# A change to a kernel

A Trainium2 kernel in raw Bass. Each change is traced through the code before it is run; then its result is given, and at the end why.

## The inputs

From the reference program:

~~~python
D_MODEL = 1024
BATCH = 1
SEQ = 512
DEPTH = 2
DEC_BATCH = 8
DEC_SEQ = 8
PAST_LEN = 256
PAGE_SIZE = 128
N_META = 16
N_EVEN = (DEPTH + 1) // 2
N_ODD = DEPTH // 2
A_HEAD_DIM = 64
A_HEADS = (D_MODEL // 2) // A_HEAD_DIM
A_KV_HEADS = 2
IDX_HEADS = 4
IDX_DIM = 64
TOPK_MAX = 256
META_BONUS = 1e30
Q_BLOCK = 128
ROPE_THETA = 500000.0
ROPE_FRAC = 4
DN_DK = 128
DN_DV = 128
DN_HEADS = (D_MODEL // 2) // DN_DV
CONV_W = 4
HG_DK = 128
HG_HEADS = D_MODEL // HG_DK
HG_DV = D_MODEL // HG_HEADS
CHUNK = 64
D_FF = 4 * D_MODEL
A_Q_W = A_HEADS * A_HEAD_DIM
A_KV_W = A_KV_HEADS * A_HEAD_DIM
IDX_Q_W = IDX_HEADS * IDX_DIM
DN_QK_W = DN_HEADS * DN_DK
DN_V_W = DN_HEADS * DN_DV
CONV_DIM = 2 * DN_QK_W + DN_V_W
EVEN_SPLITS = (A_Q_W, A_KV_W, A_KV_W, IDX_Q_W, IDX_DIM, IDX_HEADS, CONV_DIM, DN_HEADS, DN_HEADS, DN_V_W)
EVEN_IN = A_Q_W + 2 * A_KV_W + IDX_Q_W + IDX_DIM + IDX_HEADS + CONV_DIM + 2 * DN_HEADS + DN_V_W
EVEN_OUT = A_Q_W + DN_V_W
HG_F = HG_HEADS * HG_DK
~~~

The reference program's inputs, by name, type and shape:

~~~text
x_prompt: float32 [1, 512, 1024]
x_sample: float32 [8, 8, 1024]
cache_k: float32 [1, 20, 128, 2, 64]
cache_v: float32 [1, 20, 128, 2, 64]
cache_ik: float32 [1, 20, 128, 64]
state_conv: float32 [1, 8, 3, 1536]
state_delta: float32 [1, 8, 4, 128, 128]
state_hgrn: float32 [1, 8, 8, 128, 128]
page_table: int32 [8, 2]
meta: float32 [16, 1024]
ln_mix: float32 [2, 1024]
ln_ffn: float32 [2, 1024]
ln_final: float32 [1024]
w_in_e: float32 [1, 1024, 3148]
w_out_e: float32 [1, 1024, 1024]
dn_conv: float32 [1, 4, 1536]
dn_a_log: float32 [1, 4]
dn_dt_bias: float32 [1, 4]
dn_norm: float32 [1, 128]
w_in_o: float32 [1, 1024, 4096]
w_out_o: float32 [1, 1024, 1024]
hg_lb: float32 [2, 1024]
hg_norm: float32 [1, 128]
w_up: float32 [2, 1024, 4096]
w_down: float32 [2, 4096, 1024]
~~~

## The kernel

This version passes the check below. Parts that the changes do not touch are left out, as marked.

~~~python
from contextlib import ExitStack
import numpy as np
import concourse.bass as bass
from concourse import mybir
F32 = mybir.dt.float32
F32R = mybir.dt.float32r
I32 = mybir.dt.int32
ALU = mybir.AluOpType
ACT = mybir.ActivationFunctionType
AX = mybir.AxisListType
P = 128
D = 1024
KT = D // P
NS, QS = 8, 8
SAMP = NS * QS
META = 16
HEAD = SAMP + META
SEQ = 512
T = HEAD + SEQ
HALF = T // 2
NT = 1 + SEQ // P
# ... lines 22 to 29 left out
HGH = 8
CONV_W = 4
NSEG = NS + 1
EPS = 1e-6
NEG = -3.0e38
K_PROMPT = SEQ // 4 - META
# ... lines 36 to 48 left out
HC = 64
def constant_table():
# ... lines 51 to 60 left out
    parts["rotT"] = rot.T
    pos = np.concatenate([PAST + np.tile(np.arange(QS), NS), np.arange(META + SEQ)]).astype(np.float32)
    inv = (np.float32(500000.0) ** (-np.arange(half, dtype=np.float32) / np.float32(half))).astype(np.float32)
    ang = (pos[None, :] * inv[:, None]).astype(np.float32).astype(np.float64)
    cos, sin = np.ones((P, T)), np.zeros((P, T))
# ... lines 66 to 70 left out
    seg = np.full(P, -1)
    seg[:SAMP] = np.arange(SAMP) // QS
    seg[SAMP:HEAD] = NS
    same = (seg[:, None] == seg[None, :]) & (seg[:, None] >= 0)
# ... lines 75 to 79 left out
    sm = np.zeros((P, NSEG))
    sm[np.arange(HEAD), seg[:HEAD]] = 1
    parts["seg"] = sm
# ... lines 83 to 99 left out
    keep = np.ones((P, T))
    keep[:, 0:SAMP:QS] = 0
    keep[:, SAMP] = 0
    keep[:, HEAD::HC] = 0
# ... lines 104 to 111 left out
def hybrid_step(nc, x, consts, keep, at, w, wsmall, vecs, stconv, sdelta, shgrn, kvpages, ptab,
                y, krows, vrows, ikrows, convo_p, convo_s, delta_p, delta_s, hgrn_p, hgrn_s):
    ctx = ExitStack()
    with ctx:
# ... lines 116 to 119 left out
        ps = ctx.enter_context(nc.psum_tensor("ps", [P, 8, 512], F32))
# ... lines 121 to 124 left out
        NSPLIT, NX = 2 * 2 * KT * P, KT * T
        x_lo, hid, _, wsp, x_hi = overlay(("x_lo", [P, KT, T], F32R), ("hid", [P, 2, GROUP, T], F32R),
                                          ("gap", [P, NARENA - NX - NSPLIT - 2 * GROUP * T], F32),
                                          ("wsp", [P, 2, 2, KT * P], F32R), ("x_hi", [P, KT, T], F32R))
        xn = sb("xn", [P, KT, T])
        arena = sb("arena", [P, NARENA])
        h = sb("h", [P, KT, T])
# ... lines 132 to 134 left out
        sq = sb("sq", [P, 2, T])
        rn = sb("rn", [P, T])
# ... lines 137 to 140 left out
        def C(name):
            a, n = at[name]
            return cst[:, a:a + n]
# ... lines 144 to 159 left out
        proj = region(0, 24, T)
        M = 24 * T
        NSCR = 6816
        ct2 = region(M + NSCR, 2, T)
# ... lines 164 to 166 left out
        def sg(name):
            if name not in S:
                S[name] = sem(name)
            return S[name]
# ... lines 171 to 200 left out
        def act_square(n, k):
# ... lines 202 to 210 left out
            nc.scalar.activation(sq[:, k % 2, :], h[:, k, :], ACT.Square).then_inc(sg("norm_sq"), 1)
        def add_squares(eng, n):
            for k in range(1, KT - 1):
                c = (KT - 2) * n + k
                eng.wait_ge(sg("norm_sq"), KT * n + k + 1)
                if k == 1:
                    if n:
                        eng.wait_ge(sg("x_f"), KT * n)
                    eng.tensor_tensor(rn[:, :], sq[:, 0, :], sq[:, 1, :], ALU.add).then_inc(sg("norm_add"), 1)
                else:
                    eng.wait_ge(sg("norm_add"), c - 1)
                    eng.tensor_tensor(rn[:, :], rn[:, :], sq[:, k % 2, :], ALU.add).then_inc(sg("norm_add"), 1)
        def act_norm(n):
            nc.scalar.wait_ge(sg("norm_mm"), n + 1)
            act_root(rn[:, :], ps[:, 6:8, 0:HALF], 1.0 / D, C("eps"), "norm_ln", "norm_rt")
# ... lines 226 to 233 left out
        def pe_norm(n):
# ... lines 235 to 237 left out
            for last, v in enumerate((rn[:, :], sq[:, 1, :])):
                if last:
                    nc.tensor.wait_ge(sg("norm_sq"), KT * (n + 1))
                for e in range(2):
                    mm = nc.tensor.matmul(ps[:, 6 + e, 0:HALF], C("ones"), v[:, e * HALF:(e + 1) * HALF],
                                          start=(not last), stop=bool(last))
            mm.then_inc(sg("norm_mm"), 1)
        def dve_norm(n, dst):
            nc.vector.wait_ge(sg("norm_rt"), n + 1)
            for k in range(KT + 1):
                if k < KT:
                    ins = nc.vector.scalar_tensor_tensor(out=dst[:, k, :], in0=h[:, k, :],
                                                         scalar=vec[:, V_LN + 8 * n + k:V_LN + 8 * n + k + 1],
                                                         in1=rn[:, :], op0=ALU.mult, op1=ALU.mult)
# ... lines 252 to 254 left out
        def act_x_hi(src, k, ready, n):
            nc.scalar.wait_ge(sg(ready), n)
            nc.scalar.activation(x_hi[:, k, :], src[:, k, :], ACT.Copy).then_inc(sg("x_hi"), 1)
# ... lines 258 to 265 left out
        def act_w_hi(base, per, i, j):
# ... lines 267 to 269 left out
            nc.scalar.activation(wsp[:, j % 2, 0, :], ring[:, j % SLOTS, :], ACT.Copy).then_inc(w_hi, 1)
# ... lines 271 to 346 left out
        def act_ffn(n, u0, more=True):
            def step(i, last, squares=False):
                for j in range(STEP):
                    if j < STEP - 2 or not last:
                        act_w_hi(u0, STEP, i, j + 2)
                    if j < GROUP:
                        nc.scalar.wait_ge(sg("hid_sq"), 4 * GROUP * n + GROUP * i + j + 1)
                        nc.scalar.activation(hid[:, 0, j, :], sq[:, j % 2, :], ACT.Copy).then_inc(sg("hid_hi"), 1)
# ... lines 355 to 388 left out
        xn0 = region(M, KT, T)
        wsm = region(M + KT * T, KT, SMALL)
        def G(n):
            return gates[:, n, :].rearrange("p (t h) -> p t h", t=NT)
        def bct(v):
            return v.rearrange("p (o h) -> p o h", o=1).to_broadcast([P, NT, 4])
# ... lines 395 to 408 left out
        def act_small():
# ... lines 410 to 416 left out
            nc.scalar.activation(G(G_B), G(G_B), ACT.Ln, bias=C("one")).then_inc(sg("gate_act"), 1)
        ROPED = list(range(IK0, 24))
        def pe_rope(n):
# ... lines 420 to 422 left out
            for e in range(2):
                mm = nc.tensor.matmul(ps[:, 4 + e, 0:HALF], C("rotT"), proj[:, ROPED[n], e * HALF:(e + 1) * HALF],
                                      start=True, stop=True)
            mm.then_inc(sg("rope_mm"), 1)
        def pool_rope():
            for n, m in enumerate(ROPED):
                nc.gpsimd.wait_ge(sg("rope_mm"), n + 1)
                nc.gpsimd.tensor_tensor(proj[:, m, :], proj[:, m, :], C("cos"), ALU.mult).then_inc(sg("rope_c"), 1)
        def dve_rope(n, link):
            m = ROPED[n]
            nc.vector.wait_ge(sg("rope_mm"), n + 1)
            link(nc.vector.tensor_tensor(pairs(sq[:, n % 2, :]), ps[:, 4:6, 0:HALF], pairs(C("sin")), ALU.mult),
# ... lines 435 to 457 left out
        def act_tap(m):
            nc.scalar.wait_ge(bank_free, CONV_AT + m + 3)
            nc.scalar.activation(ct2[:, m % 2, SAMP:T], proj[:, m, SAMP:T], ACT.Copy, scale=tap(m, 3))\
                .then_inc(sg("conv_t"), 1)
        def dve_conv(m, link):
            nc.vector.wait_ge(sg("conv_t"), m + 1)
            for j in (2, 1, 0):
                d = 3 - j
                link(nc.vector.scalar_tensor_tensor(out=ct2[:, m % 2, SAMP + d:T], in0=proj[:, m, SAMP:T - d],
                                                    scalar=tap(m, j), in1=ct2[:, m % 2, SAMP + d:T],
                                                    op0=ALU.mult, op1=ALU.add))
            link(nc.vector.tensor_copy(ctail[:, m, :], proj[:, m, T - 3:T]), "conv_p")
# ... lines 470 to 473 left out
        l2r = [rn[:, :], ct2[:, 0, :]]
        def act_l2_squares(pair):
# ... lines 476 to 478 left out
            for n in (2 * pair, 2 * pair + 1):
                if n >= 2:
                    nc.scalar.wait_ge(sg("l2_mm"), n - 1)
                nc.scalar.activation(sq[:, n % 2, :], proj[:, n, :], ACT.Square).then_inc(sg("l2_sq"), 1)
        def act_l2_roots(pair):
            for n in (2 * pair, 2 * pair + 1):
# ... lines 485 to 487 left out
                sc_, b = (float(P), C("eps128")) if n < 4 else (1.0, C("eps"))
                act_root(l2r[n % 2], ps[:, 4 + 2 * (n % 2):6 + 2 * (n % 2), 0:HALF], sc_, b, "l2_ln", "l2_rt")
        def pe_l2(pair):
            if pair == 0:
                nc.tensor.wait_ge(sg("idx_rel"), IDX_HEADS * (NT - 1))
            for n in (2 * pair, 2 * pair + 1):
# ... lines 494 to 496 left out
                for e in range(2):
                    mm = nc.tensor.matmul(ps[:, 4 + 2 * (n % 2) + e, 0:HALF], C("ones"),
# ... lines 499 to 509 left out
        at_s = [region(GD + 5120, 4, P)] + [in_xn(4 * T + 512 * e) for e in range(4)]
        st = region(16 * T, 4, NS * P)
# ... lines 512 to 514 left out
        XL = [region(M + 6144, 4, P), rn[:, 0:512].rearrange("p (h c) -> p h c", h=4)]
# ... lines 516 to 518 left out
        egl = sb("egl", [P, NT, 4, NSEG])
# ... lines 520 to 525 left out
        def nseg(t):
            return NSEG if t == 0 else 1
        def pe_gdn_prep():
# ... lines 529 to 531 left out
            for t in range(NT):
# ... lines 533 to 537 left out
                nc.tensor.matmul(ps[0:R, 4, 0:4], C("cum" + v)[0:R, 0:R], g, start=True, stop=True)
                nc.tensor.matmul(ps[0:R, 4, 4:8], C("rest" + v)[0:R, 0:R], g, start=True, stop=True)
                ends = C("seg")[0:R, :] if t == 0 else C("one")[0:R, :]
                for hd in range(DNH):
                    mm = nc.tensor.matmul(ps[:, 4, 16 + NSEG * hd:16 + NSEG * hd + nseg(t)],
                                          g[:, hd:hd + 1].to_broadcast([R, P]), ends, start=True, stop=True)
# ... lines 544 to 547 left out
                for hd in range(DNH):
                    mm = nc.tensor.matmul(bank(5, P, R)[:, hd], g[:, hd:hd + 1].to_broadcast([R, P]),
                                          C("cum" + v)[0:R, 0:R], start=True, stop=True)
# ... lines 551 to 555 left out
                for hd in range(DNH):
                    nc.tensor.matmul(bank(6, R, R)[:, hd], kT(hd, t), qT(hd, t), start=True, stop=True)
                    nc.tensor.matmul(bank(7, R, R)[:, hd], kT(hd, t), kT(hd, t), start=True, stop=True)
                    mm = nc.tensor.transpose(bank(0, R)[:, hd], kT(hd, t), C("ident"))
                mm.then_inc(sg("gd_c"), 1)
        def dve_gdn_prep(link):
            nc.vector.wait_ge(sg("conv_out"), 32)
            for t in range(NT):
# ... lines 564 to 567 left out
                for hd in range(DNH):
                    ins = nc.vector.scalar_tensor_tensor(out=dec[e][0:R, hd, 0:R], in0=bank(5, R, R)[:, hd],
                                                         scalar=gcol[0:R, t, hd:hd + 1],
                                                         in1=C("decm" + v)[0:R, 0:R], op0=ALU.subtract, op1=ALU.add)
# ... lines 572 to 586 left out
        def act_gdn_prep():
            for t in range(NT):
# ... lines 589 to 591 left out
                nc.scalar.activation(egl[:, t, :, 0:nseg(t)],
                                     ps[:, 4, 16:16 + 4 * NSEG].rearrange("p (h s) -> p h s", h=4)[:, :, 0:nseg(t)],
# ... lines 594 to 600 left out
                for hd in range(DNH):
                    ins = nc.scalar.activation(kd[t][0:R, hd, :], bank(0, R)[:, hd], ACT.Copy,
# ... lines 603 to 606 left out
        def pool_inv():
            for n, (l, t) in enumerate(INV):
# ... lines 609 to 615 left out
                m = C(f"lev{l}")[0:R, 0:R].rearrange("p (o c) -> p o c", o=1).to_broadcast([R, 4, R])
                nc.gpsimd.tensor_tensor(XL[n % 2][0:R, :, 0:R], X[t][0:R, :, 0:R], m, ALU.mult)\
                    .then_inc(sg("inv_xl"), 1)
        def pe_inv():
            nc.tensor.wait_ge(sg("l2_rt"), 8)
            nc.tensor.wait_ge(sg("gd_kd"), NT)
            for n in range(len(INV) + 1):
                if n < len(INV):
# ... lines 624 to 634 left out
                    else:
                        if n >= 2:
                            nc.tensor.wait_ge(sg("inv_used"), n - 1)
                        for hd in range(DNH):
                            mm = nc.tensor.transpose(bank(2 + 2 * (n % 2), R, R)[:, hd], XL[n % 2][0:R, hd, 0:R],
                                                     C("ident")[0:R, 0:R])
# ... lines 641 to 655 left out
        def act_inv():
            nc.scalar.wait_ge(sg("gd_qk"), NT)
            for n, (l, t) in enumerate(INV):
                R = ROWS[t]
                if l:
# ... lines 661 to 663 left out
                    nc.scalar.activation(P1[n % 2][0:R, :, 0:R], bank(n % 2, R, R), ACT.Copy)\
                        .then_inc(sg("inv_p1"), 1)
        def dve_inv(link):
            for n, (l, t) in enumerate(INV):
                R = ROWS[t]
                nc.vector.wait_ge(sg("inv_2"), n + 1)
                if l == 0:
                    i4 = C("ident")[0:R, 0:R].rearrange("p (o c) -> p o c", o=1).to_broadcast([R, 4, R])
# ... lines 672 to 688 left out
        vmask = region(M, NSEG, P)
        oT = region(M + 2560, 4, T)
        def pe_gdn_scan():
# ... lines 692 to 702 left out
            for hd in range(DNH):
                mm = nc.tensor.transpose(bank(1, HEAD)[:, hd], rT[:, hd, 0:HEAD], C("ident"))
            mm.then_inc(sg("sc_r"), 1)
            for t in range(NT):
                R = ROWS[t]
                if t:
                    for hd in range(DNH):
                        nc.tensor.matmul(bank(1, R)[:, hd], proj[:, 8 + hd, COL0[t]:COL0[t] + R], C("ident"),
# ... lines 711 to 744 left out
        def pool_gdn_scan():
            nc.gpsimd.wait_ge(sg("sc_vn"), 1)
            for hd in range(DNH):
                if hd:
                    nc.gpsimd.wait_ge(sg("sc_kvm"), hd)
                nc.gpsimd.tensor_tensor(vmask[0:HEAD], vnew[0:HEAD, hd:hd + 1, :].to_broadcast([HEAD, NSEG, P]),
                                        C("seg")[0:HEAD, :].rearrange("p (s o) -> p s o", o=1)
                                        .to_broadcast([HEAD, NSEG, P]), ALU.mult).then_inc(sg("sc_vm"), 1)
        def act_gdn_scan():
            for t in range(NT):
                R = ROWS[t]
                nc.scalar.wait_ge(sg("sc_r"), t + 1)
                nc.scalar.activation(rbuf[0:R], bank(1, R), ACT.Copy).then_inc(sg("sc_rb"), 1)
# ... lines 758 to 762 left out
                for hd in range(DNH):
                    ins = nc.scalar.activation(vnew[0:R, hd, :], bank(2, R)[:, hd], ACT.Copy,
# ... lines 765 to 797 left out
        def gate_norm(eng, nh, o, z, nv, tag, base_bank):
            if eng == "act":
                for n in range(nh):
# ... lines 801 to 804 left out
                    nc.scalar.activation(sq[:, n % 2, :], o["v"](n), ACT.Square).then_inc(sg(tag + "_sq"), 1)
# ... lines 806 to 808 left out
                    act_root(rn[:, :], ps[:, base_bank:base_bank + 2, 0:HALF], 1.0 / P, C("eps"), tag + "_ln",
# ... lines 810 to 814 left out
            if eng == "pe":
                for n in range(nh):
# ... lines 817 to 819 left out
                    for e in range(2):
                        mm = nc.tensor.matmul(ps[:, base_bank + e, 0:HALF], C("ones"),
# ... lines 822 to 824 left out
            for n in range(nh):
                nc.vector.wait_ge(sg(tag + "_rt"), n + 1)
                dlink(nc.vector.scalar_tensor_tensor(out=o["v"](n), in0=o["v"](n), scalar=vec[:, nv:nv + 1],
                                                     in1=rn[:, :], op0=ALU.mult, op1=ALU.mult), tag + "_x")
# ... lines 829 to 911 left out
        def dve_choose(i, link):
# ... lines 913 to 915 left out
            hide = C("causal") if t else C("newb")[v]
# ... lines 917 to 932 left out
            link(nc.vector.tensor_tensor_scan(c_, C("one")[v].to_broadcast([R, W - a]), e_, 0.0,
# ... lines 934 to 939 left out
            if t:
# ... lines 941 to 945 left out
                link(nc.vector.tensor_tensor(d, d, C("causal"), ALU.min), "chosen")
            else:
# ... lines 948 to 951 left out
                link(nc.vector.tensor_tensor(d, d, C("newb")[v], ALU.min), "chosen")
        def pe_expand(a):
# ... lines 954 to 957 left out
            nc.tensor.matmul(ps[:, 7, 0:PAST + HEAD], C("expand")[0:SAMP, P * a:P * (a + 1)], sbias[0:SAMP, :],
# ... lines 959 to 965 left out
        pT = [xflat[:, 4 * T + 640 * e:4 * T + 640 * (e + 1)].rearrange("p (u c) -> p u c", u=5) for e in range(2)]
        on = xflat[:, 4 * T + 1280:4 * T + 1792]
# ... lines 968 to 1016 left out
        def pe_turn(n):
# ... lines 1018 to 1022 left out
            for u, (K, c) in enumerate(key_tiles(it)):
                tb, tc = turned(it, u)
                mm = nc.tensor.transpose(ps[0:K, tb, tc:tc + P], lm[n % 2][:, c:c + K], C("ident"))
# ... lines 1026 to 1058 left out
        def pe_o_turn(n):
# ... lines 1060 to 1067 left out
            if ITEMS[n][0] == "p":
                for u in range(4):
                    mm = nc.tensor.transpose(ps[:, 7, P * u:P * (u + 1)], on[:, P * u:P * (u + 1)], C("ident"))
            else:
                mm = nc.tensor.transpose(ps[0:HD, 7, 0:P], on[:, 0:HD], C("ident"))
# ... lines 1073 to 1092 left out
        def dve_attention(link, choice):
            for n in range(len(ITEMS) + 2):
# ... lines 1095 to 1103 left out
                if n < len(ITEMS):
                    it = ITEMS[n]
                    W = width(it)
                    b = bias[it[1]] if it[0] == "p" else ebias[:, it[2], :] if it[0] == "s" else C("metab")
# ... lines 1108 to 1132 left out
                if n - 2 in DONE:
# ... lines 1134 to 1138 left out
                    if it[0] == "p":
                        rs = rsum[:, it[1] % 2, :]
                        link(nc.vector.reciprocal(rs, rs))
                        link(nc.vector.tensor_tensor(on.rearrange("p (h c) -> p h c", h=8),
                                                     ps[:, 6, :].rearrange("p (h c) -> p h c", h=8),
                                                     rs.rearrange("p (h o) -> p h o", o=1)
                                                     .to_broadcast([P, 8, HD]), ALU.mult), "o_ev")
# ... lines 1146 to 1149 left out
        def act_attention():
            for n in range(len(ITEMS) + 2):
# ... lines 1152 to 1163 left out
                if 1 <= n <= len(ITEMS):
# ... lines 1165 to 1171 left out
                    else:
                        u, N = (1, min(it[1], 3)) if it[0] == "p" else (0, 2)
                        nc.scalar.activation(pT[m % 2][:, u:u + N, :].rearrange("p u c -> p (u c)"),
                                             ps[:, 4, 0:P * N], ACT.Copy).then_inc(sg("pr_ev_a"), 1)
                if n - 1 in SAMPLE_AT:
                    act_scores(NT - 1, [SAMPLE_AT.index(n - 1)])
                if n - 2 in DONE:
                    it, d = ITEMS[n - 2], DONE.index(n - 2)
                    nc.scalar.wait_ge(sg("o_tr"), d + 1)
                    if it[0] == "p":
                        nc.scalar.activation(xn[:, 0:4, COL0[it[1]]:COL0[it[1]] + P],
                                             ps[:, 7, :].rearrange("p (u c) -> p u c", u=4), ACT.Copy)\
                            .then_inc(sg("mix_a"), 1)
                        continue
                    for e in range(2):
# ... lines 1187 to 1194 left out
                        ins = nc.scalar.activation(dst, src, ACT.Copy)
# ... lines 1196 to 1210 left out
        def act_even():
            for u in range(U_EVEN):
# ... lines 1213 to 1215 left out
                act_evacuate(Units.even, 0, u, proj[:, m, :], ACT.Copy)
# ... lines 1217 to 1222 left out
                if u == CONV_AT + 12:
                    nc.scalar.preload_act_table_set("natural_log_exp_and_others")
# ... lines 1225 to 1262 left out
        v5 = region(M, NT, HGH * P)
        kkall = region(M + NT * HGH * P, HGH, T)
        EARLY = (B - M - NT * HGH * P) // T
        HB = M + NT * HGH * P + HGH * T
        at5 = [region(HB + NT * P * e, NT, P) for e in range(2)]
        kd5 = region(HB + 2 * NT * P, NT, P)
        hsp = region(HB + 3 * NT * P, SEQ // HC, P)
        HC0 = HB + 3 * NT * P + SEQ // HC * P
        hmask = region(HC0, NSEG, P)
        hst = [region(HC0 + NSEG * P + NS * P * e, NS, P) for e in range(2)]
        qe = region(HC0 + NSEG * P + 2 * NS * P, T)
        xt = [xn[:, k, :] for k in range(KT)]
        cb, dd, ee, kdT = (xt[0], xt[1]), (xt[2], xt[3]), (xt[4], xt[5]), (xt[6], xt[7])
        xe = [sq[:, 0, :], sq[:, 1, :]]
        hp_fin = spb[:, 0:HGH * P].rearrange("p (h c) -> p h c", h=HGH)
        oT5 = region(0, HGH, T)
        ecl = sb("ecl", [P, 2, NSEG + SEQ // HC])
        FROM = [0, 0, 0, SAMP, HEAD, HEAD]
        def v_bank(a, t):
            return (NT * a + t) % 8
        def pe_values5():
            for j in range(VUNITS):
                a, q = j // 4, j % 4
                nc.tensor.wait_ge(w_lo, Units.values + j + 1)
                nc.tensor.wait_ge(bank_free, Units.values + 2)
                wh, wl = wsp[:, j % 2, 0, :], wsp[:, j % 2, 1, :]
                for t in range(NT):
                    if a and q == 0 and v_bank(a, t) < NT:
                        nc.tensor.wait_ge(sg("v_out"), v_bank(a, t) + 1)
                    c = slice(COL0[t], COL0[t] + ROWS[t])
                    for k in range(2):
                        for x, w_ in ((x_hi, wh), (x_hi, wl), (x_lo, wh)):
                            mm = nc.tensor.matmul(ps[0:ROWS[t], v_bank(a, t), :], x[:, 2 * q + k, c],
                                                  w_[:, 512 * k:512 * (k + 1)],
                                                  start=(q == 0 and k == 0 and x is x_hi and w_ is wh),
                                                  stop=(q == 3 and k == 1 and x is x_lo))
                mm.then_inc(w_used, 1)
        def act_values5():
            for j in range(VUNITS):
                if j < VUNITS - 2:
                    act_w_hi(Units.values, VUNITS, 0, j + 2)
                if j < EARLY:
                    nc.scalar.wait_ge(bank_free, Units.values + 2)
                    act_sigmoids(j)
                a, q = j // 4, j % 4
                if q == 3:
                    nc.scalar.wait_ge(w_used, Units.values + j + 1)
                    for t in range(NT):
                        nc.scalar.activation(v5[0:ROWS[t], t, 512 * a:512 * (a + 1)], ps[0:ROWS[t], v_bank(a, t), :],
                                             ACT.Copy).then_inc(sg("v_out"), 1)
        def lower_bounds():
            dlink(nc.vector.tensor_tensor(lbv[:, 0, :], vec[:, V_LB1:V_LB1 + 8], vec[:, V_LB0:V_LB0 + 8],
                                          ALU.subtract))
            dlink(nc.vector.tensor_scalar(lbv[:, 1, :], lbv[:, 0, :], -1.0, None, ALU.mult), "lb_diff")
        def blocks(v, l):
            b = 1 << l
            return v[:, FROM[l]:T].rearrange("p (n o b) -> p n o b", o=2, b=b)
        NL = HLEVELS + 1
        def ends(v):
            out = []
            for a, n, c in ((0, NS, QS), (SAMP, 1, META), (HEAD, SEQ // HC, HC)):
                w_ = v[:, a:a + n * c].rearrange("p (n c) -> p n c", c=c)
                out.append((w_, w_[:, :, c - 1:c]))
            return out
        PERIODS = range(HGH + 2)
        def dec_no(hd, l):
            return NL * hd + 1 + l
        def act_hgrn():
            nc.scalar.wait_ge(sg("lb_diff"), 1)
            nc.scalar.wait_ge(sg("v_out"), 2 * NT)
            nc.scalar.activation(lbv[:, :, :], lbv[:, :, :], ACT.Sigmoid).then_inc(sg("lb"), 1)
            for hd in range(EARLY, HGH):
                act_sigmoids(hd)
            nc.scalar.preload_act_table_set("natural_log_exp_and_others")
            act_front_ln(0)
            act_decay(dec_no(0, -1), 0)
            act_decay(dec_no(0, 0), 0)
            for hd in PERIODS:
                for l in range(NL):
                    if hd < HGH and l < HLEVELS - 1:
# ... lines 1343 to 1348 stand in the diff
                        nc.scalar.wait_ge(sg("go_mm"), hd - 1)
                        act_root(rn[:, :], ps[:, 6:8, 0:HALF], 1.0 / P, C("eps"), "go_ln", "go_rt")
                    if l == 2 and hd + 1 < HGH:
                        act_front_ln(hd + 1)
                    if l == 5 and hd < HGH:
                        if hd:
                            nc.scalar.wait_ge(sg("hg_done"), hd)
                        nc.scalar.activation(qe, cb[hd % 2], ACT.Exp).then_inc(sg("hg_qe"), 1)
        def act_sigmoids(hd):
            nc.scalar.activation(kkall[:, hd], proj[:, hd, :], ACT.Sigmoid, scale=-1.0).then_inc(sg("hg_sig"), 1)
            nc.scalar.activation(proj[:, hd, :], proj[:, hd, :], ACT.Sigmoid).then_inc(sg("hg_sig"), 1)
        def act_front_ln(hd):
            nc.scalar.wait_ge(sg("hg_f"), hd + 1)
            nc.scalar.activation(proj[:, hd, :], proj[:, hd, :], ACT.Ln).then_inc(sg("hg_ln"), 1)
        def act_decay(i, a):
            nc.scalar.wait_ge(sg("hg_dif"), i + 1)
            if i >= 2:
                nc.scalar.wait_ge(sg("hg_mul"), i - 1)
            nc.scalar.activation(ee[i % 2][:, a:T], dd[i % 2][:, a:T], ACT.Exp).then_inc(sg("hg_exp"), 1)
        def act_hgrn_post(hd, l):
            if l == 0:
                nc.scalar.wait_ge(sg("hg_kt"), hd + 1)
                if hd:
                    nc.scalar.wait_ge(sg("hp_kv"), hd)
                nc.scalar.activation(kd5[:, 1:NT, :], ps[:, 4, :].rearrange("p (t c) -> p t c", t=4), ACT.Copy)
                nc.scalar.activation(kd5[0:HEAD, 0, :], ps[0:HEAD, 5, 0:P], ACT.Copy).then_inc(sg("hg_kdt"), 1)
# ... lines 1375 to 1389 stand in the diff
            pool_dif_end(0)
            for hd in range(HGH):
                for l in range(HLEVELS):
                    i = dec_no(hd, l)
                    nc.gpsimd.wait_ge(sg("hg_exp"), i - 1)
                    b = 1 << l
                    c_, d_ = blocks(cb[hd % 2], l), blocks(dd[i % 2], l)
                    mid = c_[:, :, 0, b - 1:b].to_broadcast([P, c_.shape[1], b])
# ... lines 1398 to 1412 stand in the diff
            if i >= 2:
                nc.gpsimd.wait_ge(sg("hg_exp"), i - 1)
            for (w_, l_), (o_, _) in zip(ends(cb[hd % 2]), ends(dd[i % 2])):
                ins = nc.gpsimd.tensor_tensor(o_, l_.to_broadcast(list(w_.shape)), w_, ALU.subtract)
            ins.then_inc(sg("hg_dif"), 1)
        def dve_front_f(hd):
            nc.vector.wait_ge(sg("hg_sig"), 2 * hd + 2)
            nc.vector.tensor_scalar(kkall[:, hd], kkall[:, hd], lbv[:, 1, hd:hd + 1], None, ALU.mult)
            nc.vector.tensor_scalar(proj[:, hd, :], proj[:, hd, :], lbv[:, 1, hd:hd + 1], lbv[:, 0, hd:hd + 1],
                                    ALU.mult, ALU.add).then_inc(sg("hg_f"), 1)
        def dve_front_scan(hd):
            nc.vector.wait_ge(sg("hg_ln"), hd + 1)
            if hd >= 2:
                nc.vector.wait_ge(sg("hg_qe"), hd - 1)
                nc.vector.wait_ge(sg("hg_dif"), NL * (hd - 1))
            nc.vector.tensor_tensor_scan(cb[hd % 2], C("sin"), proj[:, hd, :], 0.0, ALU.mult, ALU.add)\
                .then_inc(sg("hg_cb"), 1)
        def dve_front_kd(hd):
            i = dec_no(hd, -1)
            nc.vector.wait_ge(sg("hg_exp"), i + 1)
            nc.vector.wait_ge(sg("hg_f"), hd + 1)
            if hd >= 2:
                nc.vector.wait_ge(sg("hg_kt"), hd - 1)
            nc.vector.tensor_tensor(kdT[hd % 2], kkall[:, hd], ee[i % 2], ALU.mult).then_inc(sg("hg_mul"), 1)
        def dve_level(hd, l):
            n, i = NL * hd + l, dec_no(hd, l)
            nc.vector.wait_ge(sg("hg_exp"), i + 1)
            if n >= 2:
                nc.vector.wait_ge(sg("hg_g"), xe_reader(hd, l))
            e_, x_ = blocks(ee[i % 2], l), blocks(xe[l % 2], l)
            nc.vector.tensor_tensor(x_[:, :, 0, :], blocks(kkall[:, hd], l)[:, :, 0, :], e_[:, :, 0, :], ALU.mult)
            nc.vector.tensor_tensor(x_[:, :, 1, :], blocks(proj[:, 8 + hd, :], l)[:, :, 1, :], e_[:, :, 1, :],
                                    ALU.mult).then_inc(sg("hg_mul"), 1)
        def dve_hgrn(link):
            nc.vector.wait_ge(sg("hg_zero"), 2)
            nc.vector.wait_ge(sg("lb"), 1)
            nc.vector.wait_ge(sg("keep_in"), 16)
            nc.vector.wait_ge(sg("state_out"), 32)
            dve_front_f(0)
            dve_front_scan(0)
            dve_front_kd(0)
            dve_level(0, 0)
            for hd in PERIODS:
                for l in range(NL):
                    if hd < HGH and l < HLEVELS - 1:
                        dve_level(hd, l + 1)
                    if hd + 1 < HGH and l == HLEVELS - 1:
                        dve_front_kd(hd + 1)
                    if hd + 1 < HGH and l == HLEVELS:
                        dve_level(hd + 1, 0)
                    p_, g_ = hd - 1, hd - 2
                    post = 0 <= p_ < HGH
                    if l == 3 and post:
                        nc.vector.wait_ge(sg("hs_m"), p_ + 1)
                        if hd < HGH:
                            nc.vector.wait_ge(sg("hg_g"), NL * hd + 3)
                        link(nc.vector.tensor_copy(hsp[:, 0, :], ps[:, meta_bank(p_), P:2 * P]), "hs_m0")
                    if l == 0 and post:
                        take(p_, HLEVELS)
                        nc.vector.wait_ge(sg("hg_qe"), p_ + 1)
                        q = proj[:, 8 + p_, :]
                        nc.vector.tensor_tensor(q, q, qe, ALU.mult)
                        a = 0
                        for _, l_ in ends(qe):
                            n = l_.shape[1]
                            ins = nc.vector.tensor_copy(ecl[:, p_ % 2, a:a + n].rearrange("p (n o) -> p n o", o=1), l_)
                            a += n
                        link(ins, "hg_done")
                    if l and hd < HGH:
                        take(hd, l - 1)
                    if l == 1 and hd + 1 < HGH:
                        dve_front_f(hd + 1)
                    if l == 3 and hd + 1 < HGH:
                        dve_front_scan(hd + 1)
                    if l == 2 and 0 <= g_:
                        o = oT5[:, g_, :]
                        nc.vector.wait_ge(sg("go_rt"), g_ + 1)
                        link(nc.vector.scalar_tensor_tensor(out=o, in0=o, scalar=vec[:, V_HGN:V_HGN + 1],
                                                            in1=rn[:, :], op0=ALU.mult, op1=ALU.mult), "go_x")
                        nc.vector.tensor_tensor(o, o, proj[:, 16 + g_, :], ALU.mult).then_inc(sg("go_out"), 1)
                    if l == 3 and post:
                        nc.vector.wait_ge(sg("hs_kv"), p_ + 1)
# ... lines 1495 to 1500 left out
                    if l == 5 and post:
                        nc.vector.wait_ge(sg("hp_kv"), p_ + 1)
                        for c in range(SEQ // HC):
                            dst = hsp[:, c + 1, :] if c + 1 < SEQ // HC else hp_fin[:, p_, :]
                            link(nc.vector.scalar_tensor_tensor(
                                out=dst, in0=hsp[:, c, :], scalar=ecl[:, p_ % 2, NSEG + c:NSEG + c + 1],
# ... lines 1507 to 1509 left out
        def take(hd, l):
            n = NL * hd + l
            m = C("ident" if l == HLEVELS else f"lev{l}").bitcast(I32)
            nc.vector.wait_ge(sg("hg_g"), n + 1)
            if hd >= 2 and l == 0:
                nc.vector.wait_ge(sg("hp_o"), hd - 1)
            b = 2 * (n % 2)
            a_ = at5[hd % 2]
            ins = nc.vector.copy_predicated(a_[:, 1:NT, :], m.rearrange("p (o c) -> p o c", o=1)
                                            .to_broadcast([P, 4, P]),
# ... lines 1520 to 1547 left out
        def pe_hgrn():
            for hd in PERIODS:
                for l in range(NL):
                    p_ = hd - 1
                    post = 0 <= p_ < HGH
                    if l == 2 and post:
                        nc.tensor.wait_ge(sg("hg_kdt"), p_ + 1)
                        nc.tensor.wait_ge(sg("hs_vm"), p_ + 1)
                        nc.tensor.wait_ge(sg("hg_take"), min(NL * hd + 1, NL * HGH))
                        nc.tensor.matmul(ps[:, meta_bank(p_), P:2 * P], kd5[0:HEAD, 0, :], hmask[0:HEAD, NS, :],
# ... lines 1558 to 1560 left out
                    if l == 0 and 0 <= hd - 2:
                        nc.tensor.wait_ge(sg("go_sq"), hd - 1)
                        nc.tensor.wait_ge(sg("hp_s"), SEQ // HC * (hd - 1))
                        for e in range(2):
                            mm = nc.tensor.matmul(ps[:, 6 + e, 0:HALF], C("ones"), rn[:, e * HALF:(e + 1) * HALF],
# ... lines 1566 to 1569 left out
        def pe_hgrn_post(hd, l):
            vh = slice(P * hd, P * (hd + 1))
            if l == 0:
                if hd:
                    nc.tensor.wait_ge(sg("hp_ob"), hd)
                    nc.tensor.wait_ge(sg("hs_ob"), hd)
                for t in range(NT):
                    c = slice(COL0[t], COL0[t] + ROWS[t])
                    o = ps[0:HEAD, 5, 0:P] if t == 0 else ps[:, 4, P * (t - 1):P * t]
                    mm = nc.tensor.transpose(o, kdT[hd % 2][:, c], C("ident"))
                mm.then_inc(sg("hg_kt"), 1)
            if l == 1:
# ... lines 1582 to 1588 left out
                nc.tensor.matmul(ps[:, 5, 0:HEAD], v5[0:HEAD, 0, vh], at5[hd % 2][0:HEAD, 0, 0:HEAD],
                                 start=False, stop=True, skip_group_check=True).then_inc(sg("hs_o"), 1)
            if l == 2:
                if hd:
                    nc.tensor.wait_ge(sg("go_ln"), hd)
                for b in range(2):
                    mm = nc.tensor.matmul(ps[:, 6 + b, :], kd5[0:HEAD, 0, :],
                                          hmask[0:HEAD, 4 * b:4 * b + 4, :].rearrange("p s c -> p (s c)"),
                                          start=True, stop=True)
                mm.then_inc(sg("hs_kv"), 1)
            if l == 4:
                nc.tensor.wait_ge(sg("hs_s"), hd + 1)
                for c in range(SEQ // HC):
                    t, r = 1 + c // 2, slice(HC * (c % 2), HC * (c % 2) + HC)
                    mm = nc.tensor.matmul(ps[:, 6 + c % 2, P * (c // 2):P * (c // 2 + 1)], kd5[r, t, :], v5[r, t, vh],
                                          start=True, stop=True)
                mm.then_inc(sg("hp_kv"), 1)
            if l == 6:
                nc.tensor.wait_ge(sg("hs_ob"), hd + 1)
                nc.tensor.wait_ge(sg("hp_s"), SEQ // HC * (hd + 1) - 1)
                for c in range(SEQ // HC):
                    t, r = 1 + c // 2, slice(HC * (c % 2), HC * (c % 2) + HC)
                    o = ps[:, 4 + c % 2, HC * (c // 2):HC * (c // 2 + 1)]
                    nc.tensor.matmul(o, v5[r, t, vh], at5[hd % 2][r, t, r], start=True, stop=False)
                    mm = nc.tensor.matmul(o, hsp[:, c, :], proj[:, 8 + hd, HEAD + HC * c:HEAD + HC * (c + 1)],
                                          start=False, stop=True)
                mm.then_inc(sg("hp_o"), 1)
        def sp_hgrn_states(sp):
# ... lines 1617 to 1621 left out
                if hd < HGH:
                    if hd >= 2:
                        sp.wait_ge(sg("hs_out" + str(hd % 2)), 16 * (hd // 2))
                    sp.dma_start(hst[hd % 2], shgrn[:, hd]).then_inc(sg("hs_in" + str(hd % 2)), 16)
            sp.wait_ge(sg("hp_s"), SEQ // HC * HGH)
            sp.dma_start(hgrn_p, hp_fin).then_inc(sg("hp_out"), 16)
        def sp_weights(sp, a, b):
            with sp.Fori(0, b - a) as i:
                for s in range(SLOTS):
                    sp.wait_ge(w_lo, SLOTS * i + (SLOTS * a + s + 1))
                    sp.dma_start(ring[:, s, :], w[SLOTS * i + (SLOTS * (a + 1) + s)]).then_inc(w_in[s], 16)
        block = ctx.enter_context(nc.Block())
        @block.sync
        def _(sp):
            for i in range(XIN):
                c = slice(KT // XIN * i, KT // XIN * (i + 1))
                sp.dma_start(h[:, c, :], x[:, c, :]).then_inc(sg(f"x_in{i}"), 16)
            for s in range(SLOTS):
                sp.dma_start(ring[:, s, :], w[s]).then_inc(w_in[s], 16)
            sp_weights(sp, 0, U_EVEN // SLOTS)
            sp.wait_ge(sg("pt_in"), 16)
            sp.wait_ge(w_used, U_EVEN)
            for s in range(NS):
                for g in range(NPG):
                    pg = sp.value_load(pt_sb[0:1, NPG * s + g:NPG * s + g + 1], min_val=0, max_val=NPOOL - 1)
                    sp.dma_start(pages[:, s, g], kvpages[pg]).then_inc(sg("pages_in"), 16)
            sp_weights(sp, U_EVEN // SLOTS, Units.out_o // SLOTS)
            sp_hgrn_states(sp)
            sp_weights(sp, Units.out_o // SLOTS, UNITS // SLOTS - 1)
            sp.wait_ge(sg("x_f"), 5 * KT)
            sp.dma_start(y, xn[:, :, :]).then_inc(sg("y_out"), 16)
            sp.wait_ge(sg("y_out"), 16)
            sp.wait_ge(sg("hs_out0"), 16 * (HGH // 2))
            sp.wait_ge(sg("hs_out1"), 16 * (HGH // 2))
            sp.wait_ge(sg("hp_out"), 16)
        @block.gpsimd
        def _(pool):
            pool.dma_start(pt_sb[:, :], ptab).then_inc(sg("pt_in"), 16)
            pool.dma_start(hist[:, :, :, 0:CONV_W - 1], stconv).then_inc(sg("hist_in"), 16)
            pool_rope()
            pool_conv()
            pool.wait_ge(sg("roped"), len(ROPED))
            pool.dma_start(C("sin"), keep).then_inc(sg("keep_in"), 16)
            pool.dma_start(krows, proj[:, AK0, :]).then_inc(sg("rows_out"), 16)
            pool.dma_start(ikrows, proj[0:HD, IK0, :]).then_inc(sg("rows_out"), 16)
            pool.dma_start(vrows, tokm[:, :, 0:P]).then_inc(sg("rows_out"), 16)
            pool.wait_ge(sg("conv_p"), 12)
            pool.dma_start(convo_p, ctail[:, :, :]).then_inc(sg("conv_out"), 16)
            pool.dma_start(convo_s, hist).then_inc(sg("conv_out"), 16)
            pool_sample_queries()
            pool.wait_ge(sg("conv_out"), 32)
            pool.wait_ge(sg("l2_done"), 8)
            pool.wait_ge(sg("mix_a"), len(DONE))
            pool.wait_ge(sg("rows_out"), 48)
            pool.dma_start(st, sdelta).then_inc(sg("st_in"), 16)
            pool_inv()
            pool_gdn_scan()
            pool.wait_ge(sg("sc_kv0"), DNH)
            pool.wait_ge(sg("sc_s"), NT)
            pool.dma_start(delta_s, st).then_inc(sg("state_out"), 16)
            pool.dma_start(delta_p, sp_st[:, NT % 2]).then_inc(sg("state_out"), 16)
            add_squares(nc.gpsimd, 1)
            add_squares(nc.gpsimd, 2)
            pool.wait_ge(sg("v_out"), 2 * NT)
            pool_hgrn()
            add_squares(nc.gpsimd, 3)
            add_squares(nc.gpsimd, 4)
        @block.scalar
        def _(act):
            act.dma_start(cst[:, :], consts).then_inc(const_in, 16)
            act.dma_start(vec[:, :], vecs).then_inc(const_in, 16)
            act.dma_start(wsm, wsmall).then_inc(small_in, 16)
            act.wait_ge(const_in, 32)
            for k in range(KT):
                act_square(0, k)
            act_w_hi(0, GROUP, 0, 0)
            act_w_hi(0, GROUP, 0, 1)
            act_norm(0)
            act_even()
            act_attention()
# ... lines 1702 to 1707 stand in the diff
            act_w_hi(Units.out_e, GROUP, 0, 0)
            act_w_hi(Units.out_e, GROUP, 0, 1)
            for k in range(4):
                act_x_hi(xn, k, "mix_a", len(DONE))
            gate_norm("act", DNH, O_E, z_e, V_DN, "ge", 6)
            act_out(Units.out_e, 1)
            act_norm(1)
            act_ffn(0, Units.ffn0)
            act_norm(2)
            act.wait_ge(sg("state_out"), 32)
            act_dense(1, Units.odd, proj, ACT.Copy)
            act_dense(2, Units.odd + 8, region(8 * T, 16, T), ACT.Silu)
            act_values5()
            act_hgrn()
            act.wait_ge(sg("go_mm"), HGH)
            act_w_hi(Units.out_o, GROUP, 0, 0)
            act_w_hi(Units.out_o, GROUP, 0, 1)
            act.wait_ge(sg("hs_out0"), 16 * (HGH // 2))
            act.wait_ge(sg("hs_out1"), 16 * (HGH // 2))
            for k in range(KT):
                act_x_hi(oT5, k, "go_out", k + 1)
            act_out(Units.out_o, 3)
            act_norm(3)
            act_ffn(1, Units.ffn1, more=False)
            act_norm(4)
        @block.vector
        def _(dve):
            dve.wait_ge(const_in, 32)
            dlink(nc.vector.memset(mx[:, :], 0.0), "bank_free")
            dlink(nc.vector.memset(mx[:, :], 0.0), "bank_free")
            add_squares(nc.vector, 0)
            dve_w_lo(0, GROUP, 0, 0)
            dve_w_lo(0, GROUP, 0, 1)
            dve_norm(0, xn0)
            choice = dve_even(dlink)
            dve_attention(dlink, choice)
            dve_gdn_prep(dlink)
            dve_inv(dlink)
            dve_gdn_scan(dlink)
            dve_w_lo(Units.out_e, GROUP, 0, 0)
            dve_w_lo(Units.out_e, GROUP, 0, 1)
            for k in range(4):
                dve_x_lo(xn, k)
            gate_norm("dve", DNH, O_E, z_e, V_DN, "ge", 6)
            dve_out(Units.out_e)
            dve_norm(1, xn)
            dve_ffn(0, Units.ffn0)
            dve_norm(2, xn)
            dve_w_los(3, Units.odd)
            for j in range(VUNITS - 2):
                dve_w_lo(Units.values, VUNITS, 0, j + 2)
            lower_bounds()
            dve.wait_ge(sg("v_out"), 2 * NT)
            dve_hgrn(dlink)
            dve_w_lo(Units.out_o, GROUP, 0, 0)
            dve_w_lo(Units.out_o, GROUP, 0, 1)
            for k in range(KT):
                dve_x_lo(oT5, k)
            dve_out(Units.out_o)
            dve_norm(3, xn)
            dve_ffn(1, Units.ffn1, more=False)
            dve_norm(4, xn)
        @block.tensor
        def _(pe):
            pe.wait_ge(const_in, 32)
            pe_norm(0)
            pe_even()
            pe_attention()
            pe_gdn_prep()
            pe_inv()
            pe_gdn_scan()
            gate_norm("pe", DNH, O_E, z_e, V_DN, "ge", 6)
            pe_dense(1, Units.out_e, 1)
            pe_norm(1)
            pe_ffn(0, Units.ffn0)
            pe_norm(2)
            pe_dense(3, Units.odd, 3)
            pe_values5()
            pe.wait_ge(sg("v_out"), 2 * NT)
            pe_hgrn()
# ... lines 1788 to 1808 left out
def kernel(x_prompt, x_sample, cache_k, cache_v, cache_ik, state_conv, state_delta, state_hgrn, page_table,
# ... lines 1810 to 1816 left out
    def cols(v):
        return A(v).reshape(-1, P).T
# ... lines 1819 to 1847 left out
    outs = {
        "y": (P, KT, T), "krows": (P, T), "vrows": (P, NT, P), "ikrows": (HD, T), "convo_p": (P, 12, 3),
# ... lines 1850 to 1863 left out
    y = o["y"].transpose(2, 1, 0).reshape(T, D)
    kr, ikr = o["krows"].T, o["ikrows"].T
    vr = np.concatenate([o["vrows"][0:HEAD, 0]] + [o["vrows"][:, t] for t in range(1, NT)])
    cs = o["convo_s"][:, :, :, 8:11].transpose(2, 3, 1, 0).reshape(1, NS, 3, 12 * P)
    return (
        y[None, HEAD:], y[:SAMP].reshape(NS, QS, D),
        kr[SAMP:].reshape(1, 1, META + SEQ, KVH, HD), vr[SAMP:].reshape(1, 1, META + SEQ, KVH, HD),
        ikr[SAMP:].reshape(1, 1, META + SEQ, HD),
# ... lines 1872 to 1879 left out
~~~

## The check

Each version is built for the chip and then run in the instruction-level simulator with its race detector on. The run must end, and the outputs must be finite and agree with the reference within bounds. A version can fail by a data race, a semaphore race, a deadlock, NaN or inf, wrong values, a read of memory that it has not written, or a refusal by the build. The simulator fills memory that was never written with NaN and refuses most reads of bytes that still belong to an earlier tile.

## Change 1, to the kernel above

~~~diff
--- before.py
+++ after.py
@@ -1343,6 +1343,8 @@
                         act_decay(dec_no(hd, l + 1), FROM[l + 1])
                     if hd + 1 < HGH and l >= HLEVELS - 1:
                         act_decay(dec_no(hd + 1, l - HLEVELS), 0)
+                    if l == 0 and 0 <= hd - 2:
+                        act_hgrn_out(hd - 2)
                     if 0 <= hd - 1 < HGH:
                         act_hgrn_post(hd - 1, l)
                     if l == 1 and 0 <= hd - 2:
@@ -1375,15 +1377,15 @@
             if l == 2:
                 nc.scalar.wait_ge(sg("hs_o"), hd + 1)
                 nc.scalar.activation(oT5[:, hd, 0:HEAD], ps[:, 5, 0:HEAD], ACT.Copy).then_inc(sg("hs_ob"), 1)
-            if l == 6:
-                nc.scalar.wait_ge(sg("hp_o"), hd + 1)
-                nc.scalar.activation(oT5[:, hd, HEAD:T].rearrange("p (n o c) -> p o n c", o=2, c=HC),
-                                     ps[:, 4:6, 0:SEQ // 2].rearrange("p o (n c) -> p o n c", c=HC), ACT.Copy)\
-                    .then_inc(sg("hp_ob"), 1)
-                nc.scalar.wait_ge(sg("hp_ob"), hd + 1)
-                if hd:
-                    nc.scalar.wait_ge(sg("go_x"), hd)
-                nc.scalar.activation(rn[:, :], oT5[:, hd, :], ACT.Square).then_inc(sg("go_sq"), 1)
+        def act_hgrn_out(hd):
+            nc.scalar.wait_ge(sg("hp_o"), hd + 1)
+            nc.scalar.activation(oT5[:, hd, HEAD:T].rearrange("p (n o c) -> p o n c", o=2, c=HC),
+                                 ps[:, 4:6, 0:SEQ // 2].rearrange("p o (n c) -> p o n c", c=HC), ACT.Copy)\
+                .then_inc(sg("hp_ob"), 1)
+            nc.scalar.wait_ge(sg("hp_ob"), hd + 1)
+            if hd:
+                nc.scalar.wait_ge(sg("go_x"), hd)
+            nc.scalar.activation(rn[:, :], oT5[:, hd, :], ACT.Square).then_inc(sg("go_sq"), 1)
         def pool_hgrn():
             for e in range(2):
                 nc.gpsimd.memset(at5[e], 0.0).then_inc(sg("hg_zero"), 1)
@@ -1398,15 +1400,14 @@
                     nc.gpsimd.tensor_tensor(d_[:, :, 0, :], mid, c_[:, :, 0, :], ALU.subtract)
                     nc.gpsimd.tensor_tensor(d_[:, :, 1, :], c_[:, :, 1, :], mid, ALU.subtract)\
                         .then_inc(sg("hg_dif"), 1)
-                    if l == 4:
-                        if hd:
-                            nc.gpsimd.wait_ge(sg("hs_kv"), hd)
-                        nc.gpsimd.tensor_tensor(hmask[0:HEAD], v5[0:HEAD, 0:1, P * hd:P * (hd + 1)]
-                                                .to_broadcast([HEAD, NSEG, P]),
-                                                C("seg")[0:HEAD, :].rearrange("p (s o) -> p s o", o=1)
-                                                .to_broadcast([HEAD, NSEG, P]), ALU.mult).then_inc(sg("hs_vm"), 1)
                 if hd + 1 < HGH:
                     pool_dif_end(hd + 1)
+                if hd:
+                    nc.gpsimd.wait_ge(sg("hs_kv"), hd)
+                nc.gpsimd.tensor_tensor(hmask[0:HEAD], v5[0:HEAD, 0:1, P * hd:P * (hd + 1)]
+                                        .to_broadcast([HEAD, NSEG, P]),
+                                        C("seg")[0:HEAD, :].rearrange("p (s o) -> p s o", o=1)
+                                        .to_broadcast([HEAD, NSEG, P]), ALU.mult).then_inc(sg("hs_vm"), 1)
         def pool_dif_end(hd):
             i = dec_no(hd, -1)
             nc.gpsimd.wait_ge(sg("hg_cb"), hd + 1)
@@ -1702,6 +1703,7 @@
             act_gdn_prep()
             act_inv()
             nc.scalar.activation(proj[:, Z0:Z0 + 4, :], proj[:, Z0:Z0 + 4, :], ACT.Silu).then_inc(sg("z_gate"), 1)
+            nc.scalar.preload_act_table_set("natural_log_exp_and_others")
             act_gdn_scan()
             act.wait_ge(sg("sc_ob"), NT)
             act.wait_ge(sg("conv_out"), 32)
~~~

### Trace

1. The diff, hunk by hunk.
- Hunk 1: `act_hgrn` calls `act_hgrn_out(hd - 2)` at l == 0, after the decays and before `act_hgrn_post(hd - 1, l)`.
- Hunk 2: the `l == 6` block of `act_hgrn_post` becomes `act_hgrn_out`. It reads PSUM banks 4 and 5 and `oT5`, writes `oT5` and `rn`, waits on `hp_o`, `hp_ob` and `go_x`, and increments `hp_ob` and `go_sq`.
- Hunk 3: the GpSimd write of `hmask` (wait `hs_kv`, increment `hs_vm`) moves from l == 4 to after `pool_dif_end(hd + 1)`.
- Hunk 4: a table preload on ScalarE before `act_gdn_scan`.

2. Constants. `FROM` has six entries and `l == 6` occurs, so HLEVELS = 6 and NL = 7. PERIODS is 0..9, and `dec_no(hd, l) = 7·hd + 1 + l`. Heads leave at periods 2..9 as heads 0..7, so `hp_ob` and `go_sq` still end at 8. The old block ran at (period h+1, l=6) and the new one runs at (h+2, l=0). The only ScalarE instruction that moves ahead of it is `act_decay(dec_no(h+2, 1))`, present for h+2 < 8.

3. Can that decay wait on something behind `act_hgrn_out`? Take period 2, h = 0. The decay has i = 16 and waits on `hg_dif` ≥ 17 and `hg_mul` ≥ 15.
- `hg_mul` 15 is `dve_front_kd(2)` (i = 14), at VectorE (1, 5). It waits on `hg_exp` ≥ 15, `hg_f` ≥ 3 and `hg_kt` ≥ 1, all produced in period 1.
- `hg_dif` 17 is GpSimd head 2, l = 1. In the new order GpSimd first passes `pool_dif_end(2)` (count 15), then `hmask` of head 1, then l = 0 (count 16). The `hmask` write waits on `hs_kv` ≥ 1, which TensorE gives at (1, 2).
- None of these names `hp_ob` or `go_sq`, which TensorE first needs at period 2.

For the last trips, periods 8 and 9 have no decay ahead of the block, so its place in the stream is as before.

4. Does the later `hmask` write block GpSimd in a cycle? For head hd it waits on `hs_kv` ≥ hd, given by TensorE at (hd, 2) after `hs_vm` ≥ hd (the previous head's write, earlier on GpSimd) and `go_ln` ≥ hd−1.
- For hd = 2, `go_ln` 1 comes from ScalarE (2, 1). That follows the decay i = 17, which needs `hg_dif` ≥ 18 (head 2, l = 2, issued before `hmask(2)`).
- It also follows `go_mm` 1, which needs `go_sq` 1 from (2, 0).
- This wait was formerly met at l == 4. It now comes later, so it is easier to meet.

A dependency to check: ScalarE (hd, 6) runs `act_decay(dec_no(hd+1, 0))`, which sits behind `hmask(hd)` and so behind TensorE (hd, 2). The old order also had `hmask(hd)` before that difference, so no edge is added.

The consumer is TensorE (hd+1, 2), waiting on `hs_vm` ≥ hd+1. `hmask(hd)` now follows `pool_dif_end(hd+1)`, which needs `hg_cb` ≥ hd+2 from VectorE (hd, 3), a full period earlier. For hd = 7 there is no `pool_dif_end`, and `hs_kv` ≥ 7 comes from TensorE (7, 2).

5. Is `hmask` overwritten under a reader? Its readers are the meta matmul and the `hs_kv` matmuls of head hd−1. The call site of `pe_hgrn_post` is left out. The wait on `hs_kv` ≥ hd moves along unchanged, and a later write only widens the gap. The GpSimd neighbours touch `dd` and `cb`, which are different bytes.

6. Banks 4 and 5 against TensorE. The moved copy reads them after `hp_o` ≥ h+1. The next writers are the transposes of `pe_hgrn_post(h+1, 0)`, behind `wait_ge(sg("hp_ob"), hd)` with hd = h+1. The moved copy gives that count on completion.

On ScalarE the order at (2, 0) is `act_hgrn_out(0)`, then `act_hgrn_post(1, 0)` waiting on `hg_kt` ≥ 2. The `hp_ob` increment therefore precedes the wait that depends on it. With the two reversed, ScalarE would block for ever, but the diff places the new call first.

7. `rn`. The Square waits on `go_x` ≥ h, the VectorE read of the previous root at (h+1, 2). That read follows `go_rt`, so the previous `act_root` write and the TensorE ones-matmul (`go_mm`) are complete. TensorE (h+2, 0) waits on `go_sq` ≥ hd−1 = h+1 before reading `rn`. `act_root` at (h+2, 1) waits on `go_mm` ≥ hd−1. The `go_x` wait travels with the block; the diff leaves the others in place.

8. `oT5`. `region(0, HGH, T)` overlays `proj[:, 0:8]`. Head h's last read is the scan `dve_front_scan(h)`, and a later write cannot overtake it. The Square waits on `hp_ob` for columns HEAD..T. Does it also have order against columns 0..80, written at (h+1, 2) with `hs_ob`? TensorE's l == 6 block waits on `hs_ob` ≥ hd+1 before giving `hp_o`, and the copy waits on `hp_o`. The VectorE normalisation of `oT5[:, g_]` waits on `go_rt` ≥ g_+1, downstream of the Square.

9. Did anything rely on the old position for order? The decay i = 7(h+2)+2 formerly came after waits on `hp_o`, `hp_ob` and `go_x`. It writes `ee[i % 2]` and reads `dd[i % 2]`.
- Its own waits cover the reader two steps back (`hg_mul` ≥ i−1) and the writer (`hg_dif` ≥ i+1).
- Downstream, `dve_level(h+2, 1)` writes `xe[1]` under its own `hg_g` wait.
- GpSimd's next write of `dd[i % 2]`, number i+2, waits on `hg_exp` ≥ i+1.

GpSimd's l = 5 and `pool_dif_end(hd+1)` formerly followed the `hs_kv` wait. They read `cb` under `hg_cb` and write `dd` under `hg_exp`. Neither buffer is touched by the `hs_kv` matmuls. `at5[h % 2]` reuse is guarded on VectorE by `hp_o` ≥ hd−1 directly.

10. TensorE progress at (h+2, 0). It now also waits, through `go_sq` and `hp_ob`, for the decay of step 3. Does `hg_mul` ≥ i−1 or `hg_dif` ≥ i+1 need TensorE at period h+2?
- `hg_dif` 17 needs `hg_exp` ≥ 15, from ScalarE (1, 5).
- `hg_mul` 15 needs VectorE to reach (1, 5), whose earlier waits (`hs_m`, `hs_kv`, `hg_g`) are period-1 TensorE work at levels up to 4.

The gram matmuls that give `hg_g` are left out. The printed waits close no cycle.

11. Hunk 4. The same call with the same set name already appears twice on ScalarE. It has no operands and no semaphore. The Silu before it carries its own `z_gate` increment. The first printed instructions after it are Copy and Square, and the Trainium skill ("ScalarE: Activation LUTs") states that cheap functions such as copy sit in every set and that the back end places a load before any activation needing one. That page warns that a missing function gives wrong values silently, which the placed loads prevent.

12. Weighing. No fault was followed to a failure, and every semaphore total is unchanged. The riskiest moved access is the read of banks 4 and 5 one step later, closed by `nc.tensor.wait_ge(sg("hp_ob"), hd)`. Next is a possible cycle through the decay now ahead of it, which steps 3 and 10 resolve into earlier-period work. The remaining risk lies in unprinted TensorE lines. The version is expected to pass.

Verdict before the run: it passes the check (chance of passing: 88 in 100).

### Result

The version passed the check.

## Why change 1 passed

A near version deadlocked:

~~~text
DeadlockException: Deadlock detected!
simulate(): machine quiescent with 7 timeline(s) still parked — deadlock:
  The program has branches, so an instruction said to be still to come may never run.
  Core 0: PE is stuck at I-11610 (EventSemaphore, just before kernel.py:1558): hs_vm (Sem160) is 7 and must be >= 8. Everything found on this core that adds to it has run; PL I-1023 (TensorTensor, kernel.py:1407) is the last in program order.
  Core 0: ACT is stuck at I-2761 (Activation, kernel.py:1382): hp_o (Sem219) is 7 and must be >= 8. PE I-11641 (Matmult, kernel.py:1614) would add 1, but comes 28 instructions after I-11610, where PE is stuck.
[cut]
~~~

From that version to this one:

~~~diff
--- before.py
+++ after.py
@@ -1403,10 +1403,10 @@
                 if hd + 1 < HGH:
                     pool_dif_end(hd + 1)
-                    if hd:
-                        nc.gpsimd.wait_ge(sg("hs_kv"), hd)
-                    nc.gpsimd.tensor_tensor(hmask[0:HEAD], v5[0:HEAD, 0:1, P * hd:P * (hd + 1)]
-                                            .to_broadcast([HEAD, NSEG, P]),
-                                            C("seg")[0:HEAD, :].rearrange("p (s o) -> p s o", o=1)
-                                            .to_broadcast([HEAD, NSEG, P]), ALU.mult).then_inc(sg("hs_vm"), 1)
+                if hd:
+                    nc.gpsimd.wait_ge(sg("hs_kv"), hd)
+                nc.gpsimd.tensor_tensor(hmask[0:HEAD], v5[0:HEAD, 0:1, P * hd:P * (hd + 1)]
+                                        .to_broadcast([HEAD, NSEG, P]),
+                                        C("seg")[0:HEAD, :].rearrange("p (s o) -> p s o", o=1)
+                                        .to_broadcast([HEAD, NSEG, P]), ALU.mult).then_inc(sg("hs_vm"), 1)
         def pool_dif_end(hd):
             i = dec_no(hd, -1)
~~~

The change could most easily have broken at the moved `hmask` write, whose indentation sets how often `hs_vm` is raised. The rule comes from the code: TensorE at l == 2 runs `nc.tensor.wait_ge(sg("hs_vm"), p_ + 1)` for p_ = 0..7, so the increments must reach 8. Here the write and its `hs_kv` wait stand beside `if hd + 1 < HGH:`, at loop level, and the write runs for all 8 heads.

In the near version the block sat inside that `if`, which is false at hd = 7. Seven increments ran, and the message matches: "hs_vm (Sem160) is 7 and must be >= 8", with PL I-1023 as the last to add. PE stopped at I-11610 and never reached I-11641, so `hp_o` stayed at 7 and ACT stopped at I-2761, the bank 4 and 5 copy of `act_hgrn_out(7)`. That stall is a consequence, since the copy's lines are the same in both versions.

Before the change the write hung on `l == 4`, which every head meets. The Trainium skill ("Debugging Trainium Hangs") lists unsatisfiable semaphore waits as a cause of hangs, so the near version would be expected to hang a chip too (not run).

The trace in hindsight. Step 4 decided it: it ran hd = 7, found no `pool_dif_end` there, and still kept the `hmask` write for that head, though it did not count `hs_vm` to 8; step 12's unchanged totals hold.

Step 3's "None of these names `hp_ob`" holds for the trip it ran, since `hg_kt` 1 (hd = 0) skips that wait. It does not carry to later heads: there the transposes giving `hg_kt` ≥ h+1 wait on `hp_ob` ≥ h, which the previous head's copy gives earlier on ScalarE. Step 10's "levels up to 4" cannot be confirmed from the printed lines: `dve_level(1, 5)` waits on `hg_g` at `xe_reader`, left out.

Steps 5 and 10 rested on left-out TensorE lines, step 8 on the unprinted `region` base, step 11 on unprinted `act_gdn_scan` lines. The run settles those doubts for the simulator only.

To carry over. When a block that increments a semaphore is moved next to an `if hd + 1 < HGH` guard, read its indentation and count its increments through the last trip against the largest value any engine waits for.
